# A change to a kernel

A Trainium2 kernel in raw Bass. Each change is traced through the code before it is run; then its result is given, and at the end why.

## The inputs

From the reference program:

~~~python
D_MODEL = 1024
BATCH = 1
SEQ = 256
DEPTH = 2
N_MEM = 256
EPS = 1e-6
A_WIDTH = D_MODEL // 2
A_CONV = 3
B_HEADS = 8
B_HEAD_DIM = D_MODEL // (2 * B_HEADS)
DILATED_PATTERN = ((128, 1), (512, 4), (2048, 16))
C_HEADS = 8
C_HEAD_DIM = D_MODEL // C_HEADS
C_CONV = 4
C_CHUNK = 64
X_HEADS = 4
X_HEAD_DIM = 64
D_FF = 2816
N_EXPERTS = 8
TOP_K = 2
D_FF_EXPERT = D_FF // 2
N_EVEN = (DEPTH + 1) // 2
N_ODD = DEPTH // 2
N_META = 16
BLOCK = 128
D_INNER = 2 * D_MODEL
SSD_HEAD_DIM = 64
SSD_HEADS = D_INNER // SSD_HEAD_DIM
SSD_GROUPS = 8
SSD_HEADS_PER_GROUP = SSD_HEADS // SSD_GROUPS
SSD_STATE = 128
CONV_WIDTH = 4
CONV_DIM = D_INNER + 2 * SSD_GROUPS * SSD_STATE
ATTN_HEAD_DIM = 64
ATTN_Q_HEADS = D_MODEL // ATTN_HEAD_DIM
ATTN_KV_HEADS = ATTN_Q_HEADS // 4
ATTN_REP = ATTN_Q_HEADS // ATTN_KV_HEADS
D_ATTN = ATTN_Q_HEADS * ATTN_HEAD_DIM
D_KV = ATTN_KV_HEADS * ATTN_HEAD_DIM
WINDOW = 128
ROPE_THETA = 10000.0
N_BRANCH = 2
D_FF_2 = 4 * D_MODEL
def setup_inputs(seed=0):
    out = dict(first_inputs(seed))
    for name, value in second_inputs(seed + 1).items():
        if name != "x":
            out[name + "_2"] = value
    return out
def setup_inputs(seed=0):
    import zlib
    import numpy as np
    out = dict(_drawn_inputs(seed))
    spreads = {}
    factors = {'norm_xattn': 8.0,
     'ev_k_norm': 2.894,
     'xa_q_norm': 2.935,
     'norm1_g_2': 3.955,
     'b_gate_2': 8.0,
     'conv_b_2': 8.0,
     'd_skip_2': 64.0,
     'ssd_norm_g_2': 5.996,
     'q_norm_g_2': 8.0,
     'k_norm_g_2': 8.0,
     'sinks_2': 26.243,
     'norm2_g_2': 2.953}
    for name, (base, spread) in spreads.items():
        noise = np.random.default_rng([zlib.crc32(name.encode()), seed]).standard_normal(out[name].shape)
        drawn = base * np.exp(spread * noise) if base else spread * noise
        out[name] = jnp.asarray(drawn.astype(out[name].dtype))
    for name, factor in factors.items():
        out[name] = (out[name] * factor).astype(out[name].dtype)
    return out
~~~

## The kernel

This version passes the check below. Parts that the changes do not touch are left out, as marked.

~~~python
from contextlib import ExitStack
import numpy as np
import concourse.bass as bass
from concourse import mybir
F32 = mybir.dt.float32
F32R = mybir.dt.float32r
U32 = mybir.dt.uint32
ALU = mybir.AluOpType
ACT = mybir.ActivationFunctionType
AX_X = mybir.AxisListType.X
P = 128
D = 1024
KD = D // P
SEQ = 256
# ... lines 15 to 19 left out
A_CONV = 3
# ... lines 21 to 28 left out
N_META = 16
L2 = SEQ + N_META
CHUNKS2 = ((0, 16), (16, 128), (144, 128))
# ... lines 32 to 39 left out
SLOT = 2048
# ... lines 41 to 54 left out
class Segment:
    def __init__(self, name, iters, slots, units, unit0):
        self.name, self.iters, self.slots, self.units, self.unit0 = name, iters, slots, units, unit0
        self.parts, self.part_end, self.last_part, self.first_used = 0, [], [0] * len(slots), []
        seen = set()
# ... lines 60 to 69 left out
def plan_stream():
    plan, order = {}, []
    for name, kind, size in STREAM:
        segs = []
        if kind == "wide":
# ... lines 75 to 77 left out
            if size - 4 * n:
                rest = size - 4 * n
                segs.append(Segment(name, 1, [SLOT] * rest, [wide_unit(s) for s in range(rest)], 4 * n))
        elif kind == "wide_first":
            n, units = size // 4, [wide_unit(s) for s in range(4)]
            segs.append(Segment(name, 1, [SLOT] * 4, units, 0))
            segs.append(Segment(name, n - 1, [SLOT] * 4, units, 4))
            rest = size - 4 * n
            segs.append(Segment(name, 1, [SLOT] * rest, units[0:rest], 4 * n))
        elif kind == "deep":
# ... lines 88 to 90 left out
            units = [[[(u * parts + k // kt, k % kt, (k % kt) * P, k, 0) for k in range(size)]] for u in range(per)]
# ... lines 92 to 94 left out
        elif kind == "columns":
            units = [[[(u, k, k * P, k, 0) for k in range(size)]] for u in range(8)]
            segs.append(Segment(name, 1, [size * P] * 8, units, 0))
        elif kind == "flat":
            units = [[[(0, k, k * D + (2 * u + c) * P, k, 0) for k in range(2)] for c in range(2)] for u in range(4)]
            segs.append(Segment(name, 1, [SLOT], units, 0))
        else:
            units, slots = [], []
# ... lines 103 to 108 left out
        plan[name] = segs
# ... lines 110 to 113 left out
    for seg in order:
# ... lines 115 to 129 left out
        seen = list(fills)
# ... lines 131 to 156 left out
    for seg, after in zip(order, order[1:] + [None]):
        seg.after = after
# ... lines 159 to 162 left out
def split_segment(seg, n):
    a = Segment(seg.name, n, seg.slots, seg.units, seg.unit0)
    b = Segment(seg.name, seg.iters - n, seg.slots, seg.units, 0)
    for s, done in ((a, 0), (b, n)):
        s.ring, s.buf, s.full_step, s.split_cols = seg.ring, seg.buf, seg.full_step, seg.split_cols
        s.full0 = [f + done * st for f, st in zip(seg.full0, seg.full_step)]
        s.ring_free0 = [f + done * len(seg.slots) for f in seg.ring_free0]
        s.split_free0 = [f + done * seg.parts for f in seg.split_free0]
        s.unit_base = seg.unit_base + done * len(seg.units)
        s.part_base = seg.part_base + done * seg.parts
        s.slot_base = seg.slot_base + done * len(seg.slots)
        s.dram_base = seg.dram_base + done * len(seg.slots)
    a.after, b.after = b, seg.after
    return a, b
# ... lines 177 to 191 left out
    at, out = 0, {}
# ... lines 193 to 198 left out
        self.sem, self.base = sem, 0
    def at(self, n):
        return self.base + n
    def close(self, n):
        self.base += n
class Steps:
    def __init__(self, sem):
        self.sem, self.count = sem, 0
    def mark(self, ins):
        self.count += 1
        ins.then_inc(self.sem, 1)
        return self.count
    def link(self, eng, ins):
        eng.wait_ge(self.sem, self.mark(ins))
# ... lines 213 to 216 left out
        self.plan, self.order, self.n_slots = plan_stream()
# ... lines 218 to 236 left out
        self.dve_steps = Steps(self.sem("dve_step"))
        self.pool_steps = Steps(self.sem("pool_step"))
# ... lines 239 to 253 left out
        self.arena = sb("arena", [P, self.arena_cols])
# ... lines 255 to 265 left out
        self.ps = ctx.enter_context(nc.psum_tensor("ps", [P, 8, 512], F32))
    def sem(self, name):
        return self.ctx.enter_context(self.nc.semaphore(name))
    def counted(self, name):
        if name not in self.counts:
            self.counts[name] = Counted(self.sem(name))
        return self.counts[name]
    def par(self, name, first=0, n=1):
        at = self.par_at[name][0] + first
# ... lines 275 to 277 left out
    def con(self, name, first=0, n=None, rows=P):
        at, size = self.con_at[name]
        return self.consts[0:rows, at + first:at + first + (size if n is None else n)]
# ... lines 281 to 284 left out
    def area(self, at, *dims):
        n = int(np.prod(dims))
        assert at + n <= self.arena_cols, (at, n)
        v = self.arena[:, at:at + n]
        if len(dims) == 2:
            v = v.rearrange("p (a b) -> p a b", b=dims[1])
        elif len(dims) == 3:
            v = v.rearrange("p (a b c) -> p a b c", b=dims[1], c=dims[2])
        return v, at + n
# ... lines 294 to 313 left out
def round_slot(p, act, seg, j, i):
    s = seg.ring[j]
    cols = seg.split_cols[j]
# ... lines 317 to 320 left out
def rest_slot(p, dve, seg, j, i):
    s = seg.ring[j]
    cols = seg.split_cols[j]
# ... lines 324 to 335 left out
def gemm(p, name, xs, T, act_unit=None, dve_unit=None, signals=(), pair=lambda j: j % 2, before=None,
         act_late=None, dve_late=None, beside=None, first=0, lead=None):
# ... lines 338 to 409 left out
def keep_clock(p, pe, n, bank=6):
    for _ in range(n):
# ... lines 412 to 480 left out
        for slot, k, col, xk, which in chunk:
# ... lines 482 to 489 left out
def to_tokens(p, src, n_chunks, tiles, dst):
    groups = [(i, o, n, c, min(4, n_chunks - c)) for i, (o, n) in enumerate(tiles) for c in range(0, n_chunks, 4)]
    turned, moved = p.counted("turned"), p.counted("moved")
# ... lines 493 to 508 left out
def opening(p, x_tok, mem_tok, meta_tok, mem_x, memory, work):
    T = SEQ
    sq = p.u[:, :, 0:T]
    turned, moved, squares, sums, means, roots, normed, high = (p.counted(s) for s in (
# ... lines 513 to 579 left out
    q, k, v, v_mem, v_tok, gains, q_scale, fill, conv, cat, at = work
    opening_products(p, mem_x, memory, q, k, v, v_mem, v_tok, at)
    opening_attention(p, q, k, v_mem, v_tok, gains, q_scale, fill, conv, cat, mem_x[0], at)
def opening_products(p, mem_x, memory, q, k, v, v_mem, v_tok, at):
    T = SEQ
    seg = p.plan["open"][0]
    N = len(seg.units)
    mem_sq, at = p.area(at, KD, T)
    mem_n, at = p.area(at, 2, 2, T)
    sq = p.work[:, 0:8 * T].rearrange("p (b k t) -> p b k t", b=4, k=2)
# ... lines 590 to 703 left out
def opening_attention(p, q, k, v_mem, v_tok, gains, q_scale, fill, conv, cat, split, at):
    T = SEQ
    seg, opened, after = p.plan["fill"][0], p.plan["open"][0], p.plan["ev_out"][0]
    probs, at = p.area(at, 4, T)
    turned_p, at = p.area(at, 3, 2, P)
    small, at = p.area(at, 4, 8)
    masked, at = p.area(at, 3, T)
    rows, at = p.area(at, T)
    rows = rows[0:16]
    picks, at = p.area(at, 16 * 64)
    picks = picks[0:16]
    sq = p.work[:, 0:8 * T].rearrange("p (b k t) -> p b k t", b=4, k=2)
# ... lines 716 to 810 left out
        unit_high(p, pe, after, 0, SCORE, split, T, part=slice(6, 8))
# ... lines 812 to 872 left out
    def _(dve):
        mark, sem = p.dve_steps.mark, p.dve_steps.sem
# ... lines 875 to 903 left out
        dve.tensor_copy(picks.rearrange("r (c m) -> r c m", m=64), p.con("ident", n=16, rows=16)[:, :, None].to_broadcast([16, 16, 64]))
# ... lines 905 to 979 left out
    T = src.shape[-1]
# ... lines 981 to 988 left out
    T = src.shape[-1]
# ... lines 990 to 997 left out
def cross_attention(p, layer, late=None):
    T, X = SEQ, X_HEADS
    q_seg, o_seg = p.plan[f"xa_q{layer}"][0], p.plan[f"xa_o{layer}"][0]
    at = p.a0 + 12000
    q, at = p.area(at, 2, T)
    q_sq, at = p.area(at, 2, T)
    probs, at = p.area(at, X, 2, T)
    turned_p, at = p.area(at, X, 2, T)
    out, at = p.split_area(at, 2, T)
    small, at = p.area(at, 5, X, 2)
    q_scale, at = p.area(at, 2, X)
    spare, at = p.area(at, 4)
# ... lines 1010 to 1015 left out
    Q, COLS, ROWS = 4, 6, 2
# ... lines 1017 to 1032 left out
        unit_low(p, pe, q_seg, 0, Q, x, T, part=slice(0, 6))
        row_squares(2)
        pe.wait_ge(low.sem, low.at(0))
        unit_high(p, pe, q_seg, 0, Q, x, T, part=slice(6, 8))
        unit_low(p, pe, q_seg, 0, Q, x, T, part=slice(6, 8))
# ... lines 1038 to 1094 left out
        bank = p.ps[:, Q:Q + 2, 0:T]
# ... lines 1096 to 1120 left out
        link = p.dve_steps.link
# ... lines 1122 to 1169 left out
        mm = pe.matmul(p.ps[:, ROWS_BANK, 0:SEQ], p.con("ones"), p.u[:, c, 0:SEQ], start=(c == 0), stop=(c == KD - 1))
# ... lines 1171 to 1192 left out
def gated_hidden(p, gate, silu, prod, unit_base, chunk):
# ... lines 1194 to 1198 left out
    def act_late(act, u, j):
        act.wait_ge(product.sem, u + product.at(1))
        act.activation(chunk(0, u, j), prod[:, j % 2], ACT.Copy).then_inc(high.sem, 1)
    def dve_unit(dve, u, number, j, bank):
        dve.tensor_tensor(gate[:, j % 2], bank[:, 0], r, ALU.mult).then_inc(scaled.sem, 1)
        dve.tensor_tensor(prod[:, j % 2], bank[:, 1], r, ALU.mult).then_inc(p.unit_free, 1)
        dve.wait_ge(p.unit_free, number + (unit_base + 1))
        dve.wait_ge(gated.sem, u + gated.at(1))
        dve.tensor_tensor(prod[:, j % 2], silu[:, j % 2], prod[:, j % 2], ALU.mult).then_inc(product.sem, 1)
# ... lines 1208 to 1211 left out
def hidden_low(p, chunks, per):
    low = p.counted("low_ready")
    def before(pe, i, j, n):
# ... lines 1215 to 1217 left out
def dense_ffn(p):
    T, kt = SEQ, D_FF // P
    hidden, at = p.split_area(p.a0, kt, T)
    silu, at = p.area(at, 2, T)
    prod, at = p.area(at, 2, T)
    gate, at = p.area(at, 2, T)
    first = p.plan["ff_gu"][0]
    act_part, dve_part, act_late, dve_late = gated_hidden(p, gate, silu, prod, first.unit_base, lambda part, u, j: at_dyn(hidden[part], u, 1)[:, 0])
    seen = []
    def before(pe, i, j, n):
        if j == 0 and len(seen) < 2 * KD:
            first_parts(p, pe, n, seen)
    gemm(p, "ff_gu", [(p.high, p.low)], T, lambda act, i, u, j, bank: act_part(act, u, j), lambda dve, i, u, j, bank: dve_part(dve, u, u, j, bank),
         [(s, kt) for s in ("gate_scaled", "gate_ready", "product_ready", "high_ready", "low_ready")], before=before, beside=lambda: row_roots(p),
         act_late=act_late, dve_late=dve_late)
# ... lines 1233 to 1237 left out
def conv_silu(p, name, dst, T, weights, w0, n_chunks, bias, b0, units, at):
    padded, at = p.area(at, 4, T + 3)
    acc, at = p.area(at, 4, T)
    step, conved = p.counted("conv_step"), p.counted("conv_done")
# ... lines 1242 to 1255 left out
    def act_late(act, u, j):
        b = 2 * (j % 2)
        act.wait_ge(step.sem, 6 * u + step.at(6))
        act.activation(at_dyn(dst, 2 * u, 2)[:, :, 0:T], acc[:, b:b + 2], ACT.Silu).then_inc(conved.sem, 1)
    def dve_unit(dve, i, u, j, bank):
        b = 2 * (j % 2)
        dve.wait_ge(p.unit_free, u + (unit_base + 1))
        for t in range(3):
            for c in range(2):
                if t:
                    dve.wait_ge(step.sem, 6 * u + step.at(2 * t + c - 1))
                w = p.par_dyn(weights, 2 * u + (w0 + t * n_chunks + c))
                dve.scalar_tensor_tensor(acc[:, b + c], padded[:, b + c, t:t + T], w, acc[:, b + c], ALU.mult, ALU.add).then_inc(step.sem, 1)
    return dict(act_unit=act_unit, dve_unit=dve_unit, signals=[("conv_step", 6 * units), ("conv_done", units)], act_late=act_late)
def layer_odd(p):
    T, H, M, n = SEQ, C_HEADS, 2 * C_HEADS, DELTA_CHUNK
# ... lines 1272 to 1274 left out
    raw, at = p.area(p.a0, 24, T)
    gB, at = p.area(at, H, 2, n)
    DT, at = p.area(at, M, n)
    NT, at = p.area(at, M, n)
    attn, at = p.area(at, M, n)
    kd, at_k = p.area(at, H, n)
    kb, _ = p.area(at_k, H, n)
    gates, at_x = p.area(at + 2 * H * n, 8, T)
    X, at_c = p.area(at_x, M, 64)
    small, _ = p.area(at_c, 7, H, 2)
    beta, gc, eg, kdc, c_col, rho, ske = (small[:, i] for i in range(7))
    flat = lambda v: v.rearrange("p h c -> p (h c)")
    padded, _ = p.area(p.a0 + 24 * T + 3 * M * n, 4, T + 3)
    acc, _ = p.area(p.a0 + 24 * T + 2 * M * n, 4, T)
# ... lines 1289 to 1292 left out
    gc_rows, _ = p.area(at_t, n)
# ... lines 1294 to 1297 left out
    sq = p.work[:, 0:8 * T].rearrange("p (b c t) -> p b c t", b=4, c=2)
    v_tok = p.work[:, 0:M * n].rearrange("p (m t) -> p m t", t=n)
    Tm, at_u = p.area(p.a0 + 24 * T + M * n, M, 64)
    Um, _ = p.area(at_u, M, 64)
    full, _ = p.area(p.a0 + 8 * T, M, n)
    Y, at_s = p.area(p.a0, M, 64)
    S, _ = p.area(at_s, H, n)
    z0, at_z = p.area(p.a0 + 16 * T, H, n)
    z1, _ = p.area(at_z, H, n)
    w, _ = p.area(p.a0 + 24 * T + 2 * M * n, H, n)
    og, _ = p.area(p.a0 + 24 * T + M * n, H, 2, n)
    y = p.work[:, 0:8 * T].rearrange("p (h c t) -> p h c t", c=2, t=n)
    o_sq = [X.rearrange("p m t -> p (m t)").rearrange("p (h t) -> p h t", t=n), kd]
    rows = p.rstd[0:H, 0:T]
    y_split = [p.arena_r[:, o:o + 8 * T].rearrange("p (k t) -> p k t", t=T) for o in (p.a0 + 24 * T + 3 * M * n, at + 2 * H * n)]
    decays = gB[:, :, 1]
    seg, after = p.plan["od_in"][0], p.plan["od_out"][0]
# ... lines 1315 to 1320 left out
    step, conved, squared, ssk_ok, ssq_ok, ske_ok, eo_ok = (p.counted(s) for s in (
# ... lines 1322 to 1328 left out
    turned, taken, y_raw, y_in, corner, full_ok = (p.counted(s) for s in (
# ... lines 1330 to 1362 left out
    def _(pe):
# ... lines 1364 to 1385 left out
        def beside(j):
# ... lines 1387 to 1397 left out
                pe.transpose(p.ps[0:M, 6, 0:n], flat(gc), p.con("ident")).then_inc(gc_turned.sem, 1)
# ... lines 1399 to 1638 left out
    def _(dve):
        link, mark, sem = p.dve_steps.link, p.dve_steps.mark, p.dve_steps.sem
        def conv(j):
# ... lines 1642 to 1677 left out
        for j in range(U):
# ... lines 1679 to 1693 left out
            if j == 12:
                dve.wait_ge(gB_in.sem, gB_in.at(16))
                dve.tensor_tensor(kdc, gB[:, :, :, n - 1], gc, ALU.subtract).then_inc(arg_ok.sem, 1)
# ... lines 1697 to 1717 left out
        for l in range(L):
# ... lines 1719 to 1723 left out
            for a in range(2):
                ms = half(a)
                if l:
                    dve.wait_ge(tx_ok.sem, tx_ok.at(2 * l - 1 + a))
                    dve.wait_ge(t_ok.sem, t_ok.at(2 * l - 1 + a))
                    dve.tensor_tensor(Tm[:, ms], Tm[:, ms], bank8(2 + a), ALU.subtract).then_inc(t_ok.sem, 1)
                else:
                    dve.wait_ge(attn_ok.sem, attn_ok.at(4))
                    dve.wait_ge(x_ok.sem, x_ok.at(a + 1))
                    dve.tensor_tensor(Tm[:, ms], eye, X[:, ms], ALU.subtract).then_inc(t_ok.sem, 1)
                dve.wait_ge(xu_ok.sem, xu_ok.at(2 * l + a + 1))
                if l + 1 < L:
                    if l:
                        dve.wait_ge(u_ok.sem, u_ok.at(2 * l - 1 + a))
                    dve.tensor_tensor(Um[:, ms], Um[:, ms] if l else eye, bank8(4 + a), ALU.subtract).then_inc(u_ok.sem, 1)
# ... lines 1739 to 1784 left out
        for c in range(4):
            dve.wait_ge(high.sem, high.at(c + 1))
            cs = slice(2 * c, 2 * c + 2)
            dve.tensor_tensor(y_split[1][:, cs], y[:, cs].rearrange("p h c t -> p h (c t)"), y_split[0][:, cs].bitcast(F32), ALU.subtract).then_inc(low.sem, 1)
# ... lines 1789 to 1805 left out
def softplus_rows(p, bank, bias, a_log, t, na):
# ... lines 1807 to 1809 left out
        link = p.dve_steps.link
# ... lines 1811 to 1823 left out
    def _(act):
# ... lines 1825 to 1827 left out
        act.activation(t[1], t[1], ACT.Exp).then_inc(tables.sem, 1)
# ... lines 1829 to 1835 left out
    h_tok, at = p.split_area(third, 2, D)
    xg, at = p.split_area(at, KD, SEQ)
    hidden, at = p.split_area(at, D_FFE // P, P)
# ... lines 1839 to 1845 left out
def token_copies(p, act, u):
    h_tok = expert_areas(p)[0]
    turned, moved = p.counted("turned"), p.counted("moved")
    for g in ((), (), (0, 1), (2, 3, 4, 5, 6, 7))[u]:
        half, t, c0, bank = TOKEN_GROUPS[g]
        act.wait_ge(turned.sem, turned.at(g + 1))
        act.activation(h_tok[half][:, t, c0 * P:(c0 + 4) * P], p.ps[:, bank, :], ACT.Copy).then_inc(moved.sem, 1)
def moe(p):
    T, E, N = SEQ, N_EXPERTS, EXPERT_TILES
    seg, before = p.plan["moe"][0], p.plan["xa_o1"][0]
# ... lines 1856 to 1859 left out
    hid, at = p.area(0, 3, 256)
    silu, at = p.area(at, 2, 256)
    ohT = p.arena_r[:, at:at + 2 * T].rearrange("p (e t) -> p e t", t=T)
    assert at + 2 * T <= 2048
    x, at = p.area(2048, 2, E)
    top, at = p.area(at, 2, E)
    idx, at = p.area(at, 2, 2)
    chosen, at = p.area(at, 4, E)
    mask, at = p.area(at, 2, E)
    place, at = p.area(at, 2, N)
    rw, at = p.area(at, 2, 1 + N)
    rws, at = p.area(at, 4, 1 + N)
    gap, at = p.area(at, 2, 1)
    w, at = p.area(at, 2, 2)
    shares, at = p.area(at, 4, E)
    over, at = p.area(at, 3, E)
    sel, at = p.area(at, OVERFLOW, E)
    prod, at = p.area(at, 2 * OVERFLOW, E)
    ids, at = p.area(at, OVERFLOW)
    spare, at = p.area(at, 4)
    assert at <= p.third
    by_choice = lambda v: v.rearrange("p (t c) e -> p t c e", c=2)
    logits, masked, counted, totals_in, tokens, sums, means, roots, gaps, exps, weighed, placed = (p.counted(s) for s in (
        "logits_ready", "choice_ready", "ranks_ready", "totals_taken", "turned", "sums_ready", "means_ready", "roots_ready", "logit_gaps_ready",
        "router_exp_ready", "weights_ready", "slots_ready"))
    moved, gathered, x_high, x_low, rows_raw, rows_ok = (p.counted(s) for s in (
        "moved", "tokens_gathered", "gathered_high", "gathered_low", "slot_rows_ready", "slot_rows_taken"))
    gated, turned, high, low = (p.counted(s) for s in ("gate_ready", "hidden_turned", "high_ready", "low_ready"))
# ... lines 1888 to 1891 left out
    sq = p.area(p.third + 2 * SLOT, KD, L2)[0]
# ... lines 1893 to 1901 left out
    def _(pool):
# ... lines 1903 to 1905 left out
        pool.tensor_tensor(p.router[:], p.par("router", 0, KD * E).rearrange("p (k e) -> p k e", e=E),
                           p.par("norm_ffn", KD, KD)[:, :, None].to_broadcast([P, KD, E]), ALU.mult).then_inc(router_ok.sem, 1)
    @p.block.tensor
    def _(pe):
# ... lines 1910 to 1917 left out
        def choose():
            pe.wait_ge(router_ok.sem, router_ok.at(1))
            for u in range(4):
                pe.wait_ge(p.unit_free, before.unit_base + u + 1)
# ... lines 1922 to 1999 left out
        def turn_hidden(t, u):
# ... lines 2001 to 2007 left out
            mm.then_inc(turned.sem, 1)
# ... lines 2009 to 2106 left out
    def _(act):
# ... lines 2108 to 2115 left out
        def hidden_high(t, u):
            c = width(u) // P
            act.wait_ge(turned.sem, turned.at(6 * t + u + 1))
# ... lines 2119 to 2140 left out
        act.activation(gap, gap, ACT.Exp).then_inc(exps.sem, 1)
# ... lines 2142 to 2169 left out
        for s in range(4):
            act.wait_ge(added.sem, added.at(4 * PAIRS - 3 + s))
            act.activation(sq[:, 2 * s:2 * s + 2], p.h[:, 2 * s:2 * s + 2], ACT.Square).then_inc(raw_sq.sem, 1)
    @p.block.vector
    def _(dve):
        link = p.dve_steps.link
# ... lines 2176 to 2179 left out
        def hidden_low(t, u):
# ... lines 2181 to 2183 left out
            dve.tensor_tensor(hidden[1][:, cs], p.ps[:, 6 + u % 2, 0:c * P].rearrange("p (c t) -> p c t", t=P), hidden[0][:, cs].bitcast(F32),
                              ALU.subtract).then_inc(low.sem, 1)
        def output_low(t):
            dve.wait_ge(y_ok.sem, y_ok.at(t + 1))
            halves = lambda v: v[:, t % 2].rearrange("p (b d) -> p b d", b=2)
            dve.scalar_tensor_tensor(halves(y[1]), p.ps[:, 2:4, :], rows_of(t)[:, 1 + t:2 + t], halves(y[0]).bitcast(F32), ALU.mult, ALU.subtract).then_inc(p.unit_free, 1)
# ... lines 2190 to 2198 left out
        def slots_of(q):
            k = len(pair_tiles(q))
            out = oh[:, q % 2, :, 0:k * P].rearrange("p t (e s) -> p t e s", s=P)
            dve.tensor_tensor(out, p.con("ramp")[:, None, None, :].to_broadcast([P, 2, k, P]),
                              place[:, :, 2 * q:2 * q + k][:, :, :, None].to_broadcast([P, 2, k, P]), ALU.is_equal).then_inc(placed.sem, 1)
# ... lines 2204 to 2310 left out
def layer_two(p, l):
    T = L2
    skip = N_META if l == 1 else 0
    S = T - skip
    xs, at = p.area(p.a0, 32, T)
    rows, at = p.area(at, 2, T)
    at_q = at
    x = norm(p, p.h, "norm1", KD * l, T)
    small_ok = p.counted("small_ready")
    acum_ok = p.counted("acum_ready")
    H = SSD_HEADS
    dt, acum = rows[0:H, 0], rows[0:H, 1]
    tmp, _ = p.area(at_q + 8 * T + 16, 5, T)
    t = [tmp[0:H, 0], dt, tmp[0:H, 1], tmp[0:H, 2], tmp[0:H, 3]]
    na = tmp[0:H, 4, 0:1]
    def small_rows(pe):
# ... lines 2327 to 2329 left out
    def decays():
        softplus_rows(p, p.ps[0:H, 7, 0:T], p.par("dt_bias", l)[0:H], p.par("a_log", l)[0:H], t, na)
        @p.block.vector
        def _(dve):
            p.dve_steps.link(dve, dve.tensor_scalar(t[0], dt, na, -1.0, ALU.mult, ALU.mult))
            for o, n in CHUNKS2:
                ins = dve.tensor_tensor_scan(acum[:, o:o + n], t[0][:, o:o + n], t[0][:, o:o + n], 0.0, ALU.add, ALU.bypass)
            ins.then_inc(acum_ok.sem, 1)
# ... lines 2338 to 2345 stand in the diff
    y_split, _ = p.split_area(p.a0 + 16 * T, 16, S)
# ... lines 2347 to 2353 stand in the diff
    project(p, l, gates, rot, split, S, skip)
def unit_out(p, bank, c, T, apart):
    return p.ps[:, bank + c, 0:T] if apart else p.ps[:, bank, c * T:(c + 1) * T]
def unit_high(p, pe, seg, j, bank, x, T, first=0, part=slice(None), cs=(0, 1), apart=True):
    unit = seg.units[j]
    (s,) = seg.first_used[j]
# ... lines 2360 to 2366 left out
        for slot, k, col, xk, which in unit[c][part]:
            for i in range(2):
                pe.matmul(unit_out(p, bank, c, T, apart), p.wh[b][:, col:col + P], x[i][:, xk, first:first + T], start=(k == 0 and i == 0), stop=False)
def unit_low(p, pe, seg, j, bank, x, T, first=0, part=slice(None), cs=(0, 1), apart=True):
    unit = seg.units[j]
    (s,) = seg.first_used[j]
    b = seg.buf[s]
    if part.start in (None, 0):
        pe.wait_ge(p.split, seg.slot_base + s + 1)
    for c in cs[0:len(unit)]:
        chunk = unit[c]
        for slot, k, col, xk, which in chunk[part]:
# ... lines 2379 to 2385 stand in the diff
    N, M = len(seg.units), N_META
    LAST = 2 * G + 1
    dt, acum = rows[0:H, 0], rows[0:H, 1]
    s0, at = p.area(at, W)
    s1, at = p.area(at, W)
    xdt, at = p.area(at, 2, W)
# ... lines 2392 to 2417 stand in the diff
    Rg = p.u[:].rearrange("p k t -> p (k t)").rearrange("p (b r t) -> p b r t", b=2, r=R)
    B, C = xs[:, 16:24], xs[:, 24:32]
    A_FULL, A_META, Y, ST = 4, 5, 6, 7
    conved = p.counted("conv_done")
    acum_ok, rows_out = p.counted("acum_ready"), p.counted("acum_rows_out")
    meta_rows, meta_exp, meta_arg = p.counted("meta_rows_loaded"), p.counted("meta_decay_exp"), p.counted("meta_decay_arg")
    loaded = [p.counted(f"decay_rows_loaded{b}") for b in range(2)]
    cols_raw, cols_ok = p.counted("columns_turned"), p.counted("columns_ready")
# ... lines 2426 to 2436 left out
    y = xs[:, 0:16, skip:T]
    SQ_COLS = 400
    o1 = [CHUNKS2[1][0], CHUNKS2[2][0]]
    n = P
    @p.block.gpsimd
    def _(pool):
# ... lines 2443 to 2452 left out
        def load_rows(g):
            if g >= 2:
                pool.wait_ge(decay_ok.sem, decay_ok.at(2 * g - 2))
            pool.dma_start(Rg[:, g % 2], p.acum_rows[l][4 * g:4 * g + 4, :][None].to_broadcast([P, R, T])).then_inc(loaded[g % 2].sem, 16)
        def pair(i):
            if i == 0:
                return kv[:, 0:2], turned, 0
            return q[:, 2 * i - 2:2 * i, skip:T], turned[:, :, 0:S], skip
# ... lines 2461 to 2468 left out
        def rotate(i):
            v, t, first = pair(i)
            wide = lambda name: p.con(name, first, T - first)[:, None, :].to_broadcast([P, 2, T - first])
            pool.wait_ge(halves.sem, halves.at(64 * (i + 1)))
            pool.tensor_tensor(t, t, wide("sin"), ALU.mult)
            p.pool_steps.link(pool, pool.tensor_tensor(v, v, wide("cos"), ALU.mult))
            pool.tensor_tensor(v, v, t, ALU.add).then_inc(rotated.sem, 1)
        pool.wait_ge(acum_ok.sem, acum_ok.at(1))
        pool.dma_start(p.acum_rows[l], acum).then_inc(rows_out.sem, 16)
        pool.wait_ge(rows_out.sem, rows_out.at(16))
# ... lines 2479 to 2484 stand in the diff
                load_rows(j // 2 + 1)
            if j < 2 * G:
                decay_args(j)
            if odd and 3 <= j <= 11:
                rotate((j - 3) // 2)
# ... lines 2490 to 2494 left out
            if j == 16:
                pool.wait_ge(k_out.sem, k_out.at(16))
                for h in range(KV_HEADS):
                    lo = 64 * (h % 2)
                    pool.dma_start(k_spread[lo:lo + 64, h // 2], p.key_rows[l][h:h + 1].to_broadcast([64, T])).then_inc(k_back.sem, 16)
            if j == 17:
                pool.wait_ge(k_back.sem, k_back.at(64))
                pool.tensor_tensor(kv[:, 0:2], kv[:, 0:2], k_spread, ALU.mult).then_inc(k_ok.sem, 1)
    @p.block.tensor
    def _(pe):
        def turn_meta(g):
            for i, c in enumerate((2 * g, 2 * g + 1, 16 + g)):
                mm = pe.transpose(p.ps[0:M, A_META, i * P:(i + 1) * P], xs[:, c, 0:M], p.con("ident"))
# ... lines 2508 to 2537 left out
        def query_sums(u):
            pe.wait_ge(p.unit_free, seg.unit_base + 2 * u + 3)
            for c in range(2):
                for i, (o, m) in enumerate(CHUNKS2):
                    if o >= skip:
                        at = SQ_COLS + 16 * i + 4 * u + 2 * c
                        pe.matmul(p.ps[0:m, A_META, at:at + 2], sq[:, c, o - skip:o - skip + m], p.head_cols(2, 0, 2), start=True, stop=True)
# ... lines 2545 to 2549 left out
        def spreads(g):
            for i in range(g, g + 4):
                if g:
                    pe.wait_ge(scaled.sem, scaled.at(i - 3))
                pick = p.con("ident", first=i, n=1, rows=G).to_broadcast([G, P])
                pe.matmul(p.ps[:, 4 + i % 4, 0:S], pick, y_rows, start=True, stop=True).then_inc(spread.sem, 1)
        def turn_v():
            for t, (o, m) in enumerate(CHUNKS2):
                bank, at = (A_META, 256 * t - 256) if t else (A_FULL, 0)
                for c in range(2):
# ... lines 2560 to 2570 stand in the diff
                pe.wait_ge(*((dve_ok.sem, dve_ok.at(j - 1)) if j > 1 else (meta_taken.sem, meta_taken.at(1))))
            g, odd = (j - 2) // 2, j % 2
            if not odd and j >= 4:
                pe.wait_ge(sums_taken.sem, sums_taken.at((j - 2) // 2))
            if j == LAST + 1:
                pe.wait_ge(dve_ok.sem, dve_ok.at(LAST))
# ... lines 2577 to 2611 left out
    def _(act):
# ... lines 2613 to 2621 left out
        def decays(k):
# ... lines 2623 to 2633 left out
            act.activation(E[:, c], E[:, c], ACT.Exp).then_inc(decay_ok.sem, 1)
        def evict(j):
# ... lines 2636 to 2651 left out
            else:
# ... lines 2653 to 2657 left out
                for c in range(2):
                    ins = act.activation(gates[:, 2 * u + c], bank[:, c], func, bias=p.par("b_gate", l * 16 + 2 * u + c))
            ins.then_inc(p.unit_free, 1)
        def take_v():
            act.wait_ge(v_turned.sem, v_turned.at(1))
            act.activation(v_tok[0:M, 0], p.ps[0:M, A_FULL, 0:256], ACT.Copy)
            act.activation(v_tok[:, 1:3], p.ps[:, A_META, :].rearrange("p (n d) -> p n d", d=256), ACT.Copy).then_inc(v_taken.sem, 1)
        def turn_keys():
            act.wait_ge(k_ok.sem, k_ok.at(1))
            for half in range(2):
                act.activation(k_turned[64 * half:64 * half + 64], kv[64 - 64 * half:128 - 64 * half, 0:2], ACT.Copy)
# ... lines 2669 to 2676 stand in the diff
            if turns and odd:
                meta_state(j)
            round_slot(p, act, *next_slot(seg, j, 0))
            if turns:
                (copies if odd else meta_copies)(g + 1).then_inc(act_ok.sem, 1)
# ... lines 2682 to 2686 left out
            if j < 2 * G:
                decays(j)
            if j == 13:
                act.wait_ge(sums_taken.sem, sums_taken.at(6))
                act.activation(k_row, k_row, ACT.Sqrt)
                if not skip:
                    act.activation(q_scale[0:M, 0], q_scale[0:M, 0], ACT.Sqrt)
                act.activation(q_scale[:, 1:3], q_scale[:, 1:3], ACT.Sqrt).then_inc(roots.sem, 1)
# ... lines 2695 to 2704 left out
    def _(dve):
        mark, sem = p.dve_steps.mark, p.dve_steps.sem
# ... lines 2707 to 2718 left out
        def take(g, c, j):
# ... lines 2720 to 2723 left out
            dve.tensor_tensor(cbm[:], p.ps[:, A_FULL, 3 * P:4 * P], tri[:], ALU.mult).then_inc(taken.sem, 1)
# ... lines 2725 to 2733 left out
        def take_y(g, o, m, at):
            for c in range(2):
                v = xs[:, 2 * g + c, o:o + m]
                ins = dve.scalar_tensor_tensor(v, v, p.par("d_skip", l * 16 + 2 * g + c), p.ps[:, Y, at + c * m:at + c * m + m], ALU.mult, ALU.add)
            return ins
        def gate_y(g, j):
            dve.wait_ge(p.unit_free, seg.unit_base + j + 1)
            dve.wait_ge(dve_ok.sem, dve_ok.at(j))
            v = xs[:, 2 * g:2 * g + 2, skip:T]
            dve.tensor_tensor(v, v, ztmp, ALU.mult).then_inc(z_taken.sem, 1)
            dve.wait_ge(z_taken.sem, z_taken.at(g + 1))
            p.dve_steps.link(dve, dve.tensor_tensor(y_sq, v, v, ALU.mult))
# ... lines 2746 to 2753 left out
            dve.wait_ge(spread.sem, spread.at(g + 1))
            for c in range(2 * g, 2 * g + 2):
                ins = dve.scalar_tensor_tensor(y[:, c], y[:, c], p.par("ssd_norm", l * 16 + c), p.ps[:, 4 + g % 4, 0:S], ALU.mult, ALU.mult)
            ins.then_inc(scaled.sem, 1)
        def low_part(g):
# ... lines 2759 to 2774 stand in the diff
        p.dve_steps.link(dve, dve.tensor_tensor(ddec0[0:M], cols[0:M, 0, 0], e0[0:M, :, M - 1], ALU.mult))
        for j in range(N):
# ... lines 2777 to 2782 stand in the diff
                        ins = take(g + 1, 0, j)
                else:
                    ins = take(g, 1, j)
                    if g + 1 < G:
                        ins = take_meta(g + 1, j)
                dve.wait_ge(b_ok.sem, b_ok.at(j))
                if odd:
                    if j > 1:
                        ins = take_y(g, o1[1], n, 0)
                    if g + 1 < G and not skip:
                        ins = take_y(g + 1, 0, M, W)
                else:
                    take_y(g, o1[0], n, 0)
                    p.dve_steps.link(dve, dve.tensor_tensor(heads(s1[:]), heads(s0[:]), wide(gl[:, g % 2], P), ALU.mult))
                    ins = dve.tensor_tensor(s1[:], s1[:], p.ps[:, ST, 0:W], ALU.add)
# ... lines 2798 to 2812 left out
            if j == LAST + 2:
                dve.wait_ge(sums_taken.sem, sums_taken.at(G + 1))
                dve.tensor_scalar(y_rows, y_rows, 1.0 / W, EPS, ALU.mult, ALU.add).then_inc(means.sem, 1)
# ... lines 2816 to 2838 left out
def attention_down(p, l, q, kv, k_turned, v_tok, q_scale, skip, x, gates, S, at):
    HEADS = 2
    steps = [(hp, i) for hp in range(ATTN_HEADS // HEADS) for i, (first, _) in enumerate(CHUNKS2) if first >= skip]
    probs, at = p.area(at, 4, HEADS * (L2 + 1))
    probs = probs.rearrange("p b (h k) -> p b h k", h=HEADS)
    turned_p, at = p.area(at, 2, HEADS * 3 * P)
    turned_p = turned_p.rearrange("p b (h n t) -> p b h n t", h=HEADS, n=3)
    small, at = p.area(at, 4, 4, HEADS)
# ... lines 2847 to 2853 left out
    after = p.plan[f"attn_down{l}"][0]
# ... lines 2855 to 2875 left out
    def _(pe):
# ... lines 2877 to 2897 left out
        def do_heads(k):
# ... lines 2899 to 2904 left out
            last = len(tiles(k)) - 1
# ... lines 2906 to 2910 left out
        def do_quarter(n):
            j, part = n // 4, n % 4
            if j == 0 and part < 2:
                pe.wait_ge(lowered.sem, lowered.base - 4 + 4 * part)
            ks = slice(0, half) if part % 2 == 0 else slice(half, 2 * half)
            (unit_high if part < 2 else unit_low)(p, pe, seg, j, j % 2, x, S, 0, ks)
        pe.wait_ge(scaled.sem, scaled.base)
# ... lines 2918 to 2935 left out
    def _(dve):
        mark, sem = p.dve_steps.mark, p.dve_steps.sem
# ... lines 2938 to 2945 left out
        def low_part(k):
            high_out, low_out = outputs(k)
            dve.wait_ge(high.sem, high.at(k + 1))
            dve.tensor_tensor(low_out, p.ps[:, HEAD + k % 2, 0:sizes(k)[0]], high_out.bitcast(F32), ALU.subtract).then_inc(moved.sem, 1)
        for k in range(N + 4):
            if k < N:
# ... lines 2952 to 2964 left out
                dve.wait_ge(sem, p.dve_steps.count)
# ... lines 2966 to 2975 left out
            if 1 <= k < N + 1:
                dve.wait_ge(sem, inverse_at)
                dve.tensor_tensor(ov, ov, osm[:, 3][:, :, None].to_broadcast([oq, HEADS, ok]), ALU.mult).then_inc(prob_ok.sem, 1)
# ... lines 2979 to 2988 left out
    def _(act):
# ... lines 2990 to 3008 left out
        def do_out(k):
# ... lines 3010 to 3012 left out
            act.activation(p.high[:, hp, first - skip:first - skip + nq], p.ps[:, HEAD + k % 2, 0:nq], ACT.Copy).then_inc(high.sem, 1)
# ... lines 3014 to 3024 left out
def project(p, l, gates, rot, split, S, skip):
# ... lines 3026 to 3029 left out
    bank = lambda j: 0 if j % 2 else 6
    @p.block.tensor
    def _(pe):
        x = (p.high, p.low)
        pe.wait_ge(moved.sem, moved.base)
        unit_high(p, pe, down, 0, bank(0), x, S, part=slice(6, 8))
# ... lines 3036 to 3040 left out
        unit_high(p, pe, out, 0, bank(0), split, S, part=slice(0, 6))
        pe.wait_ge(low.sem, low.at(N))
        unit_high(p, pe, out, 0, bank(0), split, S, part=slice(6, 8))
# ... lines 3044 to 3048 left out
    def _(act):
        for j in range(N):
            round_slot(p, act, *next_slot(down, j, 0))
            act.wait_ge(merged.sem, merged.at(j + 1))
            act.activation(split[0][:, 2 * j:2 * j + 2], gates[:, 2 * j:2 * j + 2], ACT.Copy).then_inc(high.sem, 1)
# ... lines 3054 to 3057 left out
    def _(dve):
        for j in range(N):
# ... lines 3060 to 3062 left out
            dve.tensor_tensor(rot, p.ps[:, bank(j):bank(j) + 2, 0:S], gates[:, 8 + 2 * j:10 + 2 * j], ALU.mult).then_inc(p.unit_free, 1)
            dve.wait_ge(p.unit_free, down.unit_base + j + 1)
            dve.tensor_tensor(gates[:, cs], gates[:, cs], rot, ALU.add).then_inc(merged.sem, 1)
            dve.wait_ge(high.sem, high.at(j + 1))
            dve.tensor_tensor(split[1][:, cs], gates[:, cs], split[0][:, cs].bitcast(F32), ALU.subtract).then_inc(low.sem, 1)
# ... lines 3068 to 3087 left out
def mlp_two(p, l):
    skip = N_META if l == 1 else 0
    T = L2 - skip
    h = p.h[:, :, skip:L2]
    hidden, at = p.split_area(p.a0, FF2 // P, T)
    relu, at = p.area(at, 2, T)
    square, at = p.area(at, 4, T)
    back, at = p.area(at, 2, T)
# ... lines 3096 to 3099 left out
    seen = []
    def before(pe, i, j, n):
# ... lines 3102 to 3114 left out
    def dve_unit(dve, i, u, j, bank):
        b = 2 * (j % 2)
        dve.wait_ge(p.unit_free, u + (seg.unit_base + 1))
        dve.tensor_tensor(square[:, b:b + 2], relu, relu, ALU.mult).then_inc(squared.sem, 1)
        dve.wait_ge(high.sem, u + high.at(1))
        dve.tensor_tensor(at_dyn(hidden[1], 2 * u, 2), square[:, b:b + 2], at_dyn(hidden[0], 2 * u, 2).bitcast(F32), ALU.subtract).then_inc(low.sem, 1)
# ... lines 3121 to 3139 left out
def build(nc, weights, params, consts, x, mem, meta, out):
    with ExitStack() as ctx:
# ... lines 3142 to 3145 left out
        p.mem_k, at = p.area(0, 4, SEQ)
        p.mem_v, at = p.area(at, 4, SEQ)
        p.a0 = at
        memory, at = p.area(at, KD, SEQ)
        conv, _ = p.area(p.a0, 4, SEQ + A_CONV - 1)
        mem_x0, at = p.split_area(at, KD, SEQ)
# ... lines 3152 to 3158 left out
        v_tok, at = p.area(at, 2, 512)
# ... lines 3160 to 3164 left out
        q_scale, free = p.area(free, 16)
# ... lines 3166 to 3169 left out
        def _(sp):
# ... lines 3171 to 3183 left out
            sp.dma_start(meta_tok[0:N_META, 0], meta).then_inc(p.meta_loaded, 16)
# ... lines 3185 to 3187 left out
            for seg in p.order[1:]:
                def body(i):
                    n = len(seg.slots)
                    for j, cols in enumerate(seg.slots):
# ... lines 3192 to 3203 left out
                        sp.dma_start(p.ring[:, s, 0:cols], src[:, 0:cols]).then_inc(p.full[s], 16)
# ... lines 3205 to 3224 left out
def pack_weights(a):
# ... lines 3226 to 3250 left out
    ev_in, kv = np.asarray(a["ev_w_in"][0]), np.asarray(a["xa_w_kv"])
# ... lines 3252 to 3297 left out
def pack_params(a):
# ... lines 3299 to 3308 left out
    skip = np.asarray(a["d_skip_2"])
# ... lines 3310 to 3326 left out
def make_consts():
# ... lines 3328 to 3336 left out
    count = np.zeros((SEQ, SEQ))
# ... lines 3338 to 3377 left out
~~~

## The check

Each version is built for the chip and then run in the instruction-level simulator with its race detector on. The run must end, and the outputs must be finite and agree with the reference within bounds. A version can fail by a data race, a semaphore race, a deadlock, NaN or inf, wrong values, a read of memory that it has not written, or a refusal by the build. The simulator fills memory that was never written with NaN and refuses most reads of bytes that still belong to an earlier tile.

## Change 1, to the kernel above

~~~diff
--- before.py
+++ after.py
@@ -2338,8 +2338,39 @@
     conv = conv_silu(p, f"xbc{l}", xs, T, "conv_w", l * CONV2 * 32, 32, "conv_b", l * 32, 16, at_q)
     first_round, rest = split_segment(p.plan[f"xbc{l}"][0], 1)
     rest.unit0 = len(rest.units)
-    p.plan[f"xbc{l}"] = [first_round, rest]
-    gemm(p, f"xbc{l}", x, T, **conv, beside=decays, lead=small_rows)
+    middle, last = split_segment(rest, rest.iters - 1)
+    last.unit0 = rest.unit0 + middle.iters * len(rest.units)
+    p.plan[f"xbc{l}"] = [first_round, middle, last]
+    LAST_UNIT = last.unit0 + len(last.units) - 1
+    early, _ = p.area(at_q + 2920, 3 * 2 * H + H * N_META + H + P)
+    cols = early[:, 0:6 * H].rearrange("p (n s h) -> p n s h", n=3, s=2)
+    e0 = early[:, 6 * H:6 * H + H * N_META].rearrange("p (h t) -> p h t", t=N_META)
+    ddec0 = early[:, 6 * H + H * N_META:7 * H + H * N_META]
+    tri = early[:, 7 * H + H * N_META:]
+    cols_raw, cols_ok, meta_arg, meta_exp = (p.counted(n) for n in ("columns_turned", "columns_ready", "meta_decay_arg", "meta_decay_exp"))
+    COLS, seen = 6, []
+    def turn_columns(pe, i, j, n):
+        seen.append(n)
+        if n == 0 and seen.count(0) == 2 * (LAST_UNIT - 1) + 1:
+            pe.wait_ge(acum_ok.sem, acum_ok.at(1))
+            for ci, (o, m) in enumerate(CHUNKS2):
+                pe.transpose(p.ps[0:m, COLS, ci * 64:ci * 64 + H], dt[:, o:o + m], p.con("ident", n=H, rows=H))
+                mm = pe.transpose(p.ps[0:m, COLS, ci * 64 + H:ci * 64 + 2 * H], acum[:, o:o + m], p.con("ident", n=H, rows=H))
+            mm.then_inc(cols_raw.sem, 1)
+    conv_act, conv_dve = conv["act_late"], conv["dve_unit"]
+    def act_late(act, u, j):
+        if isinstance(u, int) and u == LAST_UNIT:
+            act.wait_ge(meta_arg.sem, meta_arg.at(1))
+            act.activation(e0[0:N_META], e0[0:N_META], ACT.Exp).then_inc(meta_exp.sem, 1)
+        conv_act(act, u, j)
+    def dve_unit(dve, i, u, j, bank):
+        if isinstance(u, int) and u == LAST_UNIT:
+            dve.wait_ge(cols_raw.sem, cols_raw.at(1))
+            cols_bank = p.ps[:, COLS, 0:6 * H].rearrange("p (c s h) -> p c s h", c=3, s=2)
+            dve.tensor_copy(cols[0:N_META, 0], cols_bank[0:N_META, 0])
+            dve.tensor_copy(cols[:, 1:3], cols_bank[:, 1:3]).then_inc(cols_ok.sem, 1)
+        conv_dve(dve, i, u, j, bank)
+    gemm(p, f"xbc{l}", x, T, **{**conv, "act_late": act_late, "dve_unit": dve_unit}, beside=decays, lead=small_rows, before=turn_columns)
     q, at = p.area(p.a0 + 48 * T, 8, T)
     kv, at = p.area(at, 4, T)
     gates, at = p.area(at, 16, S)
@@ -2347,7 +2378,7 @@
     v_tok = p.work[:, 0:768].rearrange("p (n d) -> p n d", d=256)
     k_turned = p.work[:, 768:768 + 2 * T].rearrange("p (k t) -> p k t", t=T)
     q_scale, _ = p.area(p.arena_cols - 48, 3, ATTN_HEADS)
-    mix(p, l, x[0], xs, rows, q, kv, gates, y_split, v_tok, k_turned, q_scale, skip, at_q, at)
+    mix(p, l, x[0], xs, rows, q, kv, gates, y_split, v_tok, k_turned, q_scale, skip, at_q, at, (cols, e0, ddec0, tri))
     attention_down(p, l, q, kv, k_turned, v_tok, q_scale, skip, y_split, gates, S, p.a0)
     rot, _ = p.area(p.a0, 2, S)
     split, _ = p.split_area(p.a0 + 16 * T, 8, S)
@@ -2379,7 +2410,7 @@
             mm = pe.matmul(unit_out(p, bank, c, T, apart), p.wl[b][:, col:col + P], x[0][:, xk, first:first + T], start=False, stop=(k == len(chunk) - 1))
     if part.stop in (None, len(chunk)) and c == len(unit) - 1:
         mm.then_inc(p.part_done, 1)
-def mix(p, l, x, xs, rows, q, kv, gates, y_split, v_tok, k_turned, q_scale, skip, at, spare):
+def mix(p, l, x, xs, rows, q, kv, gates, y_split, v_tok, k_turned, q_scale, skip, at, spare, early):
     T, S = L2, L2 - skip
     H, R, G, W = SSD_HEADS, SSD_R, SSD_GROUPS, SSD_R * SSD_P
     seg = p.plan[f"mix{l}"][0]
@@ -2392,26 +2423,24 @@
     xdec, at = p.area(at, W)
     b_tok, at = p.area(at, P)
     cbm, at = p.area(at, P)
-    tri, at = p.area(at, P)
     gl, at = p.area(at, 2, R)
     ztmp, at = p.area(at, 2, S)
     xdt0, at = p.area(at, W)
     xdec0, at = p.area(at, W)
     b_tok0, at = p.area(at, P)
     mt0, at = p.area(at, R, M)
-    cols, at = p.area(at, 3, 2, H)
-    e0, at = p.area(at, H, M)
-    ddec0, at = p.area(at, H)
-    assert at <= p.a0 + 48 * T
+    assert at <= p.a0 + 34 * T + 2920
+    cols, e0, ddec0, tri = early
+    assert p.a0 + 34 * T + 2920 + 7 * H + H * M + P <= p.a0 + 48 * T
     k_spread = rows
     y_sq, spare = p.area(spare, 2, S)
     k_row, spare = p.area(spare, T)
     k_row = k_row[0:KV_HEADS]
     assert spare <= p.arena_cols - 48
     y_rows = p.rstd[0:G, 0:S]
-    early = gates[:, 0:8, :].rearrange("p k t -> p (k t)")
-    sq = early[:, 544:544 + 2 * T].rearrange("p (k t) -> p k t", k=2)
-    turned = early[:, 1088:1088 + 2 * T].rearrange("p (k t) -> p k t", k=2)
+    unused = gates[:, 0:8, :].rearrange("p k t -> p (k t)")
+    sq = unused[:, 544:544 + 2 * T].rearrange("p (k t) -> p k t", k=2)
+    turned = unused[:, 1088:1088 + 2 * T].rearrange("p (k t) -> p k t", k=2)
     late = gates[:, 8:16, :].rearrange("p k t -> p (k t)")
     E = late[:, 0:1024].rearrange("p (b r t) -> p b r t", b=2, t=P)
     eR = late[:, 1024:2048].rearrange("p (b r t) -> p b r t", b=2, t=P)
@@ -2479,6 +2508,9 @@
         pool.dma_start(e0[0:M], p.acum_rows[l][:, 0:M][None].to_broadcast([M, H, M])).then_inc(meta_rows.sem, 16)
         load_rows(0)
         pool.wait_ge(cols_ok.sem, cols_ok.at(1))
+        pool.wait_ge(meta_rows.sem, meta_rows.at(16))
+        p.pool_steps.link(pool, pool.tensor_tensor(e0[0:M], e0[0:M], cols[0:M, 0, 1][:, :, None].to_broadcast([M, H, M]), ALU.subtract))
+        pool.tensor_scalar(e0[0:M], e0[0:M], 0.0, None, ALU.min).then_inc(meta_arg.sem, 1)
         for j in range(LAST + 1):
             odd = j % 2
             if not odd and j // 2 + 1 < G:
@@ -2560,11 +2592,6 @@
                     mm = pe.transpose(p.ps[0:m, bank, at + c * P:at + c * P + P], kv[:, 2 + c, o:o + m], p.con("ident"))
             mm.then_inc(v_turned.sem, 1)
         pe.wait_ge(conved.sem, conved.base - 2)
-        pe.wait_ge(acum_ok.sem, acum_ok.at(1))
-        for ci, (o, m) in enumerate(CHUNKS2):
-            pe.transpose(p.ps[0:m, Y, ci * 64:ci * 64 + H], dt[:, o:o + m], p.con("ident", n=H, rows=H))
-            mm = pe.transpose(p.ps[0:m, Y, ci * 64 + H:ci * 64 + 2 * H], acum[:, o:o + m], p.con("ident", n=H, rows=H))
-        mm.then_inc(cols_raw.sem, 1)
         for j in range(N):
             if 0 < j <= LAST:
                 pe.wait_ge(act_ok.sem, act_ok.at(min(j, LAST - 1)))
@@ -2669,8 +2696,6 @@
         def high_part(g):
             act.wait_ge(scaled.sem, scaled.at(g + 1))
             act.activation(y_split[0][:, 2 * g:2 * g + 2], y[:, 2 * g:2 * g + 2], ACT.Copy).then_inc(high.sem, 1)
-        act.wait_ge(meta_arg.sem, meta_arg.at(1))
-        act.activation(e0[0:M], e0[0:M], ACT.Exp).then_inc(meta_exp.sem, 1)
         for j in range(N):
             g, odd = (j - 2) // 2, j % 2
             turns = j <= LAST and g + 1 < G
@@ -2759,16 +2784,7 @@
             cs = slice(2 * g, 2 * g + 2)
             dve.wait_ge(high.sem, high.at(g + 1))
             dve.tensor_tensor(y_split[1][:, cs], y[:, cs], y_split[0][:, cs].bitcast(F32), ALU.subtract).then_inc(lowered.sem, 1)
-        dve.wait_ge(conved.sem, conved.base)
         tri_at = mark(dve.tensor_scalar(tri[:], p.con("below"), -1.0, None, ALU.is_gt))
-        dve.wait_ge(cols_raw.sem, cols_raw.at(1))
-        cols_bank = p.ps[:, Y, 0:6 * H].rearrange("p (c s h) -> p c s h", c=3, s=2)
-        meta_at = mark(dve.tensor_copy(cols[0:M, 0], cols_bank[0:M, 0]))
-        dve.tensor_copy(cols[:, 1:3], cols_bank[:, 1:3]).then_inc(cols_ok.sem, 1)
-        dve.wait_ge(meta_rows.sem, meta_rows.at(16))
-        dve.wait_ge(sem, meta_at)
-        p.dve_steps.link(dve, dve.tensor_tensor(e0[0:M], e0[0:M], cols[0:M, 0, 1][:, :, None].to_broadcast([M, H, M]), ALU.subtract))
-        dve.tensor_scalar(e0[0:M], e0[0:M], 0.0, None, ALU.min).then_inc(meta_arg.sem, 1)
         dve.wait_ge(meta_exp.sem, meta_exp.at(1))
         dve.wait_ge(sem, tri_at)
         p.dve_steps.link(dve, dve.tensor_tensor(e0[0:M], e0[0:M], tri[0:M, 0:M][:, None, :].to_broadcast([M, H, M]), ALU.mult))
@@ -2777,6 +2793,7 @@
             g, odd = (j - 2) // 2, j % 2
             if j == 0:
                 take_meta(0, j)
+                dve.wait_ge(conved.sem, conved.base)
             elif j <= LAST:
                 if odd:
                     if g + 1 < G:
~~~

### Trace

1. Hunks in order.
 - 2338: the xbc stream is split into `first_round`, `middle`, `last`. A new `early` area at `at_q + 2920` holds `cols`, `e0`, `ddec0`, `tri`. `turn_columns` puts six transposes into PSUM bank 6 from the gemm's `before` hook. `act_late` adds the Exp of `e0`, and `dve_unit` adds the copies to `cols`, both at unit `LAST_UNIT`.
 - 2347, 2379: `mix` receives `early`.
 - 2392: the four local areas go, two asserts appear, and a local name becomes `unused`.
 - 2479: Pool gains the subtract and min on `e0`, and increments `meta_arg`.
 - 2560: PE loses the transposes in bank `Y`.
 - 2669: ACT loses the Exp.
 - 2759, 2777: DVE loses the copies and the subtract/min. Its `conved` wait moves to after `take_meta(0, j)` at j = 0.

2. Split arithmetic. `conv_silu(..., 32, ..., 16, at_q)` covers 16 units, two chunks each. Wide streams carry four slots, hence four units, per iteration, so there are 4 iterations. `first_round` has 1 and `rest` has 3 with `rest.unit0 = 4`. `split_segment(rest, 2)` gives `middle` 2 iterations with unit0 4. `last` has 1 iteration, and unit0 is reset to 4 + 2*4 = 12. `LAST_UNIT` = 12 + 4 - 1 = 15. `last` gets `full0`, `ring_free0`, `unit_base` and the others advanced by 2 iterations.

3. Does `first_round.after` go stale? It still points at `rest`, not at `middle`. `middle` is built with `done = 0`, so its ring, buffers and first counts equal those of `rest`. Anything reading first-iteration fields through `after` gets the same values. `last.after` is `rest.after`. The loader walks `p.order`, which is unchanged. This closes by the `(a, 0)` pair.

4. Space. From `at_q`: s0, s1 512; xdt 1024; xdec 1280; b_tok 1408; cbm 1536; gl 1544; ztmp at S = 272 gives 2088; xdt0 2344; xdec0 2600; b_tok0 2728; mt0 2792. The first assert (2920) holds with 128 columns left. `early` is 192 + 512 + 32 + 128 = 864, ending at 3784, against 14*272 = 3808. Both asserts hold.

5. Does `early` overlap live data during the conv? `padded` is 4*275 = 1100 and `acc` 1088, ending at 2188. `tmp` starts at 2192 and takes 1360, ending at 3552, so it overlaps `cols` and `e0`. `tmp` serves `t` and `na`. Its consumers end with the scans that increment `acum_ok`. The transposes begin with `pe.wait_ge(acum_ok.sem, acum_ok.at(1))`, and the `cols` copies wait for `cols_raw`. The Pool DMA into `e0` comes after its own `acum_ok` wait. `tri` starts at 3656, past `tmp`. The overlap is ordered.

6. Operands. Pool touches only SBUF (`e0`, `cols`). DVE reads PSUM as a single source into SBUF. The transposes write 32 columns each at ci*64 and ci*64 + 32, ending at 192 in bank 6, which matches the `c s h` view. Chunk 0 writes 16 rows, and `cols[0:N_META, 0]` copies just 16. The identity is 32 by 32 for 32-partition inputs. All are legal. The gemm's own banks are in left-out lines.

7. Handoff, assuming the transposes are issued: PE increments `cols_raw`; DVE at unit 15 waits for it before its conv, copies, and increments `cols_ok`. Only the second copy increments; the DVE queue is strict FIFO per the Trainium skill's PSUM page, and the increment sits on the producing engine's later instruction. Pool waits for `cols_ok` and `meta_rows`, links subtract to min, and increments `meta_arg`. ACT's late part of unit 15 waits for that, then runs Exp. DVE's copies precede its own conv of unit 15, so no cycle arises. `ddec0` and the `tri` multiply wait for `meta_exp`. With the increment present, the chain is complete.

8. Is the increment emitted? The condition is `n == 0 and seen.count(0) == 2 * (LAST_UNIT - 1) + 1`, which is 29. In `dense_ffn` the hook is bounded by `len(seen) < 2 * KD` for j = 0, which fits 16 calls per unit: two chunks, with n from 0 to 7. So n == 0 occurs twice per unit that calls the hook, and the 29th is reached, provided every unit is traced by Python.

9. Are they all traced? `u` reaches the callbacks as something that may be no int: the diff itself tests `isinstance(u, int)`. `at_dyn(dst, 2 * u, 2)` and `p.par_dyn(weights, 2 * u + ...)` are register-style addressing. The split of `last` from a three-iteration `rest` serves only to make `u` an int there. A loop with a register index calls its Python body once, while the engine repeats the emitted instructions.

10. Hand count under that reading. `first_round`: units 0 to 3, zeros 1 to 8. `middle`: the body is traced once for its four units, zeros 9 to 16, though executed twice. `last`: units 12 to 15, zeros 17 to 24. The list ends at 24, so 29 is never reached, and neither the transposes nor `mm.then_inc(cols_raw.sem, 1)` enters the PE program. The old transposes in `mix` were removed, so no other printed line increments `cols_raw`.

11. Consequence. In `last`, `u` is the int 15 and DVE emits `dve.wait_ge(cols_raw.sem, cols_raw.at(1))`. This never passes. `cols_ok` stays down, Pool stays before `meta_arg`, and ACT stays at its late part of unit 15. DVE never performs the conv of unit 15. Every engine downstream stops.

12. The gemm and loop helper lines (338 to 409 and near 294 to 313) are left out. If they unroll a two-iteration loop in Python, at least on PE, the count reaches 29 and step 7's chain works.

13. Remaining place: `take_meta(0, j)` before the `conved` wait. Its body is left out. PE still waits `conved.base - 2`, and the complete `conved` wait comes at j = 0 directly after, before the conv-dependent later work. No fault is visible.

14. Weighing: space, overlaps, operand rules and the semaphore chain hold. The one serious fault is the trace-time count of 29 against 24 traced zeros, which would strand DVE on `cols_raw`. It is certain if the middle segment is a hardware loop, as the dynamic indexing suggests, and absent if PE is unrolled. The forecast is a hang, with real doubt because the helper is unseen.

Verdict before the run: it deadlocks (chance of passing: 42 in 100).

### Result

The version failed with a data race.

~~~text
RaceCondition: Single-core race (core 0)
WRITE(arena) without proper synchronization with prior op READ(arena) which is Activation instruction #942, but this WRITE is only synchronized with Activation instructions through #941.
Prior Instruction I-16277 : ACT Activation wait:S[conv_step]>=168 out=[dt.float32@arena_set+8160:[[21632, 128], [1, 544]]] in=[dt.float32@arena_set+10892:[[21632, 128], [1, 544]], 0, 1, 0] func=ActivationFunctionType.Silu  update:S[conv_done]++1
Current Instruction I-18353 : DVE TensorTensor out=[dt.float32@arena_set+11336:[[21632, 16], [1, 256]]] in=[dt.float32@ps_set+2560:[[4096, 16], [1, 256]], dt.float32@arena_set+12168:[[21632, 16], [1, 4], [0, 64]]] op=AluOpType.mult 
~~~

## Trying a fix

The current instruction is a DVE multiply from PSUM bank 5 (2560 = 5*512, `A_META`) into arena 11336: likely the `xdt0` write in `take_meta(0, 0)`. The prior one is ACT's last conv Silu, reading 10892 to 11436. With `at_q` = 9248, `xdt0` starts at 9248 + 2088 = 11336, while `acc[:, 2:4]` spans 10892 to 11436, so 100 columns overlap. DVE has waited only for `meta_exp`, and `act_late` issues that Exp before `conv_act`, so DVE knows ACT through #941 but not Silu #942. The change set this off by moving `dve.wait_ge(conved.sem, conved.base)` below `take_meta(0, j)`. The full `conv_done` count has to precede that call. Placing it directly before keeps the `tri`, `e0` and `ddec0` work early, since `early` starts at 12168.

~~~diff
--- before.py
+++ after.py
@@ -2793,6 +2793,6 @@
             g, odd = (j - 2) // 2, j % 2
             if j == 0:
+                dve.wait_ge(conved.sem, conved.base)
                 take_meta(0, j)
-                dve.wait_ge(conved.sem, conved.base)
             elif j <= LAST:
                 if odd:
~~~

The wait now covers the last Silu before anything is written over `acc`. DVE has issued its own unit 15 conv by then, and ACT needs nothing from `take_meta` to finish that Silu, so no cycle arises. Counts and space totals stay the same. The remaining risk is a second fault in left-out lines: Pool now leaves its `cols_ok` wait before the conv ends, though its printed targets lie outside `padded` and `acc`. Chance of passing: 85 in 100.

The patched version passed the check.

The run confirms that full `conv_done` before `take_meta(0, j)` closes the race; the patched version was not run on a chip. It cures the fault and gives up the overlap of `take_meta(0, 0)` with the last SiLU. "has to precede that call" is no must: starting `xdt0` past `acc`, in the spare columns, is another way to remove the reported overlap. Whether it suffices for all that `take_meta` writes rests on left-out lines.

## Why change 1 failed

The rule is the one the Trainium skill's architecture page gives: engines order only through semaphores, so scratch of an earlier phase is free for another engine only after a signal that covers its last read. Before the change the `conved` wait ahead of all this DVE work protected these lines. At S = 272, the layer of the message, `tri`'s 128 columns ahead of `gl` did so too: they put `xdt0` at 2216, past `acc`'s end at 2188. At S = 256 `xdt0` already began at 2184. A chip is exposed too: a late SiLU would read overwritten values.

The trace in hindsight. Step 13 met one of the two deciding moves, the call ahead of the `conved` wait, and let it go with "No fault is visible". It considered the conv's outputs, not its scratch. The numbers were already set down: step 4 has `ztmp` ending at 2088, where `xdt0` begins, and step 5 has `acc` ending at 2188. Step 5 compared the scratch with `early` alone, never with the areas `mix` lays over the same `at_q`. Step 4 did not note that taking `tri` out slid `xdt0` from 2216 to 2088.

Steps 10 and 11 were wrong: DVE got past the `cols_raw` wait and read `cols`, so the transposes were issued, and the count of 24 traced zeros does not hold. It rested on two zeros per unit (step 8) and on a body traced once (step 9); which of them fails cannot be told, as the gemm and loop lines are left out. The patched version keeps the 29 condition and has no hang. Step 14 is wrong too: the overlaps did not hold, and the count was not the fault. The area sums of steps 4 and 5 hold.

To carry over. When a wait for an earlier phase is moved behind other work, compare every buffer that work may write with the earlier phase's scratch as well as its outputs. A semaphore raised before an engine's last read does not cover that read.
